# A change to a kernel

A Trainium2 kernel in raw Bass. Each change is traced through the code before it is run; then its result is given, and at the end why.

## The inputs

From the reference program:

~~~python
D_MODEL = 1024
BATCH = 1
SEQ = 512
DEPTH = 1
HG_HEADS = 4
HG_DK = 128
HG_DV = 128
HG_K = HG_HEADS * HG_DK
HG_V = HG_HEADS * HG_DV
HG_CHUNK = 64
NSA_HEADS = 8
NSA_KV = 2
NSA_DH = 64
NSA_HPG = NSA_HEADS // NSA_KV
NSA_Q = NSA_HEADS * NSA_DH
NSA_KVW = NSA_KV * NSA_DH
CMP_BLOCK = 32
CMP_STRIDE = 16
CMP_HID = 128
SEL_BLOCK = 64
SEL_TOPK = 8
WINDOW = 512
Q_BLOCK = 128
FORCE_BONUS = 1000.0
REL_BUCKETS = 32
REL_MAX_DIST = 1024
D_FF = 4 * D_MODEL
EPS = 1e-6
NEG_BIG = -1e30
_SPLITS = (HG_K, HG_K, HG_V, HG_V, NSA_Q, NSA_KVW, NSA_KVW, NSA_KVW, NSA_KVW, NSA_KVW, NSA_KVW, 3 * NSA_HEADS, D_MODEL, D_MODEL)
IN_COLS = sum(_SPLITS)
kernel_name = "hybrid_hgrn2_nsa_block"
_drawn_inputs = setup_inputs
def setup_inputs(seed: int = 0) -> dict:
    key = jax.random.key(seed)
    ks = jax.random.split(key, 17)
    f32 = jnp.float32
    def nrm(k, shape, scale):
        return jax.random.normal(k, shape, f32) * scale
    def gain(k, shape):
        return 1.0 + 0.02 * jax.random.normal(k, shape, f32)
    return {
        "x": nrm(ks[0], (BATCH, SEQ, D_MODEL), 1.0),
        "rel_bias": nrm(ks[1], (REL_BUCKETS, NSA_HEADS), 0.5),
        "hg_lb_logits": nrm(ks[2], (DEPTH, HG_K), 0.5),
        "norm_mix": gain(ks[3], (DEPTH, D_MODEL)),
        "w_in": nrm(ks[4], (DEPTH, D_MODEL, IN_COLS), D_MODEL ** -0.5),
        "hg_out_gain": gain(ks[5], (DEPTH, HG_DV)),
        "nsa_qk_gain": gain(ks[6], (DEPTH, 4, NSA_DH)),
        "cmp_pos": nrm(ks[7], (DEPTH, 2, CMP_BLOCK, NSA_DH), 0.02),
        "cmp_w1": nrm(ks[8], (DEPTH, 2, CMP_BLOCK * NSA_DH, CMP_HID), (CMP_BLOCK * NSA_DH) ** -0.5),
        "cmp_b1": nrm(ks[9], (DEPTH, 2, CMP_HID), 0.01),
        "cmp_w2": nrm(ks[10], (DEPTH, 2, CMP_HID, NSA_DH), CMP_HID ** -0.5),
        "w_branch_a": nrm(ks[11], (DEPTH, HG_V, D_MODEL), HG_V ** -0.5),
        "w_branch_b": nrm(ks[12], (DEPTH, NSA_Q, D_MODEL), NSA_Q ** -0.5),
        "w_out": nrm(ks[13], (DEPTH, D_MODEL, D_MODEL), D_MODEL ** -0.5),
        "norm_mlp": gain(ks[14], (DEPTH, D_MODEL)),
        "w_up": nrm(ks[15], (DEPTH, D_MODEL, D_FF), D_MODEL ** -0.5),
        "w_down": nrm(ks[16], (DEPTH, D_FF, D_MODEL), 0.5 * D_FF ** -0.5),
    }
def setup_inputs(seed=0):
    import zlib
    import numpy as np
    out = dict(_drawn_inputs(seed))
    spreads = {}
    factors = {'norm_mix': 3.583,
     'hg_out_gain': 7.643,
     'nsa_qk_gain': 8.0,
     'cmp_pos': 35.0,
     'cmp_b1': 57.837,
     'norm_mlp': 15.783,
     'rel_bias': 5.58}
    for name, (base, spread) in spreads.items():
        noise = np.random.default_rng([zlib.crc32(name.encode()), seed]).standard_normal(out[name].shape)
        drawn = base * np.exp(spread * noise) if base else spread * noise
        out[name] = jnp.asarray(drawn.astype(out[name].dtype))
    for name, factor in factors.items():
        out[name] = (out[name] * factor).astype(out[name].dtype)
    return out
~~~

## The kernel

This version passes the check below. Parts that the changes do not touch are left out, as marked.

~~~python
from contextlib import ExitStack
import numpy as np
import concourse.bass as bass
from concourse import mybir
F32 = mybir.dt.float32
F32R = mybir.dt.float32r
U8 = mybir.dt.uint8
ACT = mybir.ActivationFunctionType
ALU = mybir.AluOpType
AX_X = mybir.AxisListType.X
P = 128
D = 1024
S = 512
KT = D // P
ST = S // P
HG = 4
NH = 8
# ... lines 18 to 24 left out
NSPLIT = 2
# ... lines 26 to 28 left out
TW = 640
CHUNKS = [f"{a}{h}" for h in range(HG) for a in "fq"] + [f"i{c}" for c in range(4)]
# ... lines 31 to 38 left out
AT = {name: n for n, name in enumerate(CHUNKS)}
# ... lines 40 to 52 stand in the diff
        base = (nc.sbuf_base + 31) // 32 * 32
        def at(name, kb, shape, dt=F32):
            return nc.alloc_sbuf_tensor_at(name, shape, dt, offset=base + int(kb * 1024))
        def sem(name):
            return ctx.enter_context(nc.semaphore(name))
        ones = at("ones", 0, [P, P])
        pair_ones = at("pair_ones", 0.5, [P, P])
        ident = at("ident", 1, [P, P])
        mask = at("mask", 1.5, [P, 6 * 256], U8)
        mask_f = at("mask_f", 190.5, [P, 5 * 16 + 32])
        small = at("small", 3.75, [P, 128])
        g_mix, g_mlp = small[:, 0:8], small[:, 8:16]
# ... lines 65 to 70 stand in the diff
        wsp = at("wsp", 52.5, [P, 2, NSPLIT, CW], F32R)
# ... lines 72 to 78 stand in the diff
        f = at("f", 92.5, [P, HG, S])
        e = at("e", 100.5, [P, HG, S])
        tot = at("tot", 100.5, [P, HG * S])
        sc = at("sc", 108.5, [P, HG, 10, P])
        near = at("near", 156.5, [P, 16, 32])
        v_i = at("v_i", 128.5, [P, ST, S])
        gs = at("gs", 136.5, [P, HG, S])
        oahi = at("oahi", 144.5, [P, HG, S], F32R)
        oalo = at("oalo", 152.5, [P, HG, S], F32R)
        qn = at("qn", 160.5, [P, 4, S])
# ... lines 89 to 101 stand in the diff
        xsp = [at("xsp_k", 194.5, [P, 16, 2, 64], F32R), at("xsp_v", 148.5, [P, 16, 2, 64], F32R)]
        o_ring = at("o_ring", 190.5, [P, 2, S])
        p_ring = at("p_ring", 124.5, [P, 3, 2, S])
        p_last = [at("p_last0", 202.5, [P, S]), at("p_last1", 1.5, [P, S])]
# ... lines 106 to 112 stand in the diff
        ghi = at("ghi", 68.5, [P, KT, S], F32R)
        glo = at("glo", 84.5, [P, KT, S], F32R)
        r_ring = at("r_ring", 4.5, [P, 2, S])
        u_ring = at("u_ring", 8.5, [P, 2, S])
# ... lines 117 to 135 stand in the diff
        w_split = sem("w_split")
        w_open = sem("w_open")
# ... lines 138 to 144 stand in the diff
        bias_in = sem("bias_in")
        x_again = sem("x_again")
        set_up = sem("set_up")
        lines_copied = sem("lines_copied")
        y_read = sem("y_read")
        gs_raw = sem("gs_raw")
        free = [sem("bank0_read"), sem("bank1_read")]
        stat_in = sem("stat_in")
        stat_out = sem("stat_out")
        rs_ready = sem("rs_ready")
# ... lines 155 to 164 stand in the diff
        raw_placed, xf_clear = sem("raw_placed"), sem("xf_clear")
        sc_kept = [sem("sc_kept6"), sem("sc_kept7")]
        tok_copied = sem("tok_copied")
# ... lines 168 to 171 left out
        raw_copied = sem("raw_copied")
# ... lines 173 to 188 left out
        mix_f, mix_hi, mix_lo = sem("mix_f"), sem("mix_hi"), sem("mix_lo")
# ... lines 190 to 199 stand in the diff
        users += ["ga4", "ga5", "ga6", "ga7", "gb0", "gb1"]
        users += ["pad1"] * (len(users) % 2)
# ... lines 202 to 206 left out
        USE = {name: n for n, name in enumerate(users)}
        U0 = len(users)
        def bank_of(name):
            return bank[USE[name] % 2]
# ... lines 211 to 215 left out
        @block.sync
# ... lines 217 to 227 stand in the diff
            with sp.Fori(0, (N_CHUNKS - FIRST) // 4) as i:
                for j in range(4):
                    sp.wait_ge(w_split, 4 * i + (FIRST + j - NRAW + 1))
                    load(4 * i + (FIRST + j), (FIRST + j) % NRAW)
        @block.gpsimd
        def _(pool):
            def split(c, raw, two):
                pool.tensor_scalar(whi[:, two, :], wraw[:, raw, :], 1.0, 0.0, ALU.mult, ALU.add).then_inc(w_hi, 1)
                pool.wait_ge(w_hi, c + 1)
                pool.tensor_tensor(wlo[:, two, :], wraw[:, raw, :], whi[:, two, :].bitcast(F32),
                                   ALU.subtract).then_inc(w_split, 1)
            def split_straight(c):
                pool.wait_ge(w_landed[c % NRAW], 16 * (c // NRAW + 1))
# ... lines 241 to 253 stand in the diff
                n = (qb + 1) * P
# ... lines 255 to 275 left out
        def _(pe):
            def take(name):
                c = AT[name]
                pe.wait_ge(w_split, c + 1)
                return whi[:, c % NSPLIT, :], wlo[:, c % NSPLIT, :]
            def claim(name):
                n = USE[name]
                if n >= 2:
                    pe.wait_ge(free[n % 2], n // 2)
                return bank[n % 2]
            def three(out_, wh, wl, mh, ml, first, last):
                pe.matmul(out_, wh, mh, start=first, stop=False)
                pe.matmul(out_, wh, ml, start=False, stop=False)
                return pe.matmul(out_, wl, mh, start=False, stop=last)
            def project(name, hi=None, lo=None, each_k=None):
                hi = hhi if hi is None else hi
                lo = hlo if lo is None else lo
                wh, wl = take(name)
                to = claim(name)
                for k in range(KT):
                    if each_k is not None:
                        each_k(k)
                    c = slice(k * P, k * P + P)
# ... lines 299 to 319 stand in the diff
                    wh, wl = take(name)
                    for kk in range(nk):
                        c = slice(kk * cols, kk * cols + cols)
                        for t in range(ST):
                            to = bank[2 + t][:, 0:cols]
# ... lines 325 to 327 left out
                            last = pe.matmul(to, hl, wh[:, c], start=False, stop=k == KT - 1)
                        k += 1
# ... lines 330 to 335 stand in the diff
            def sc_bank():
# ... lines 337 to 341 left out
            def own(pair):
                to = None
                for h in (2 * pair, 2 * pair + 1):
                    pe.wait_ge(kq_ready, h + 1)
                    to = sc_bank() if to is None else to
# ... lines 347 to 354 left out
            def near_level(n):
                m = LEVELS[n]
                pe.wait_ge(decayed, n + 1)
                to = sc_bank()
# ... lines 359 to 621 left out
            for half in range(HALVES):
# ... lines 623 to 635 left out
                with pe.Fori(0, KT // 2) as i:
                    for j in range(2):
                        b = (r0 + j) % 2
                        pe.wait_ge(free[b], i + (r0 + j) // 2)
                        for part in range(2):
                            slot = (c0 + 2 * j + part) % NSPLIT
                            pe.wait_ge(w_split, 4 * i + (c0 + 2 * j + part + 1))
                            for k in range(8):
                                kk = 8 * part + k
                                if j == 0:
                                    pe.wait_ge(u_lo, half * UP_T + kk + 1)
                                c = slice(k * P, k * P + P)
                                last = three(bank[b][:], whi[:, slot, c], wlo[:, slot, c], uhi[:, kk, :],
                                             ulo[:, kk, :], kk == 0, kk == 15)
# ... lines 650 to 657 stand in the diff
            def link(ins):
                steps[0] += 1
                ins.then_inc(act_step, 1)
                act.wait_ge(act_step, steps[0])
            rs = [0]
            outs = [0]
# ... lines 664 to 723 stand in the diff
                        for a in range(2):
# ... lines 725 to 732 stand in the diff
                               ).then_inc(xc_hi, 1)
            blocks(0)
# ... lines 735 to 750 stand in the diff
                rows, c = slice(32 * j, 32 * j + 32), slice(32 * j, 32 * j + 32)
                last = act.activation(sc[rows, :, 0:4, c], near[rows, :, :].rearrange("p (h t) c -> p h t c", h=HG),
# ... lines 753 to 756 left out
            for n in range(2):
                act.wait_ge(sc_done, SC_128 + n + 1)
                act.activation(sc[:, 2 * n:2 * n + 2, 4:6, :].rearrange("p h b t -> p h (b t)"),
# ... lines 760 to 767 stand in the diff
                               scale=-2.0 * 0.7978845608028654).then_inc(cexp, 1)
            def copy_hidden(j):
                act.wait_ge(w_used, AT[f"c{j}1"] + 1)
# ... lines 771 to 802 stand in the diff
                act.wait_ge(o_done, h + 1)
                act.wait_ge(stat_out, 7 if h < 2 else 7 + h)
                act.activation(sq[:, h % 2, :], bank[2 + h][:], ACT.Square).then_inc(stat_in, 1)
            square_o(0)
# ... lines 807 to 816 stand in the diff
                act.wait_ge(oa_f, h + 1)
                act.activation(oahi[:, h, :], o_ring[:, h % 2, :], ACT.Copy).then_inc(oa_hi, 1)
# ... lines 819 to 836 stand in the diff
                if gi >= 2:
                    act.wait_ge(pv_done[0], 2 * (gi - 2) + qb // 2 + 1)
                to = (pt_low, pt_high)[qb // 2][gi % 2]
                c = qb % 2 * P
                act.activation(to[:, 0, 0:qb + 1, c:c + P], bank[4][:, 0:(qb + 1) * P].rearrange("p (k q) -> p k q", q=P),
                               ACT.Copy).then_inc(pt_ready[0], 1)
# ... lines 843 to 846 left out
            for t in range(NT + VALUES - 1):
                if LAG <= t < NT + LAG:
                    evacuate(t - LAG)
                if t < NT:
                    n = (t % 4 + 1) * P
                    for g in range(2):
                        act.wait_ge(s_shift[g], t + 1)
                        p_ = p_tile(t, g, n)
                        act.activation(p_, p_, ACT.Exp, scale=-1.0, bias=mins[:, t % 4, g:g + 1],
# ... lines 856 to 863 stand in the diff
                act.wait_ge(free[USE[name] % 2], USE[name] // 2 + 1)
# ... lines 865 to 868 left out
            for n in range(KT):
                act.wait_ge(mix_f, n + 1)
                act.activation(hhi[:, n, :], rstd[:, n % 2, :], ACT.Copy).then_inc(mix_hi, 1)
# ... lines 872 to 897 left out
        def _(dve):
            steps = [0]
            def link(ins):
                steps[0] += 1
                ins.then_inc(dve_step, 1)
                dve.wait_ge(dve_step, steps[0])
            def leave(ins, name):
                ins.then_inc(free[USE[name] % 2], 1)
            dve.memset(ones[:], 1.0).then_inc(set_up, 1)
            link(dve.memset(pair_ones[:], 0.0))
            dve.memset(pair_ones[0:64, 0:64], 1.0)
            dve.memset(eps, EPS)
# ... lines 910 to 951 stand in the diff
# ... lines 952 to 976 left out
            def keep_near(n):
                m = LEVELS[n]
                to = flat.rearrange("p (n two m) -> p n two m", two=2, m=m)
# ... lines 980 to 994 left out
            def norm(raw, gain):
                n = normed_n[0]
                dve.wait_ge(rs_ready, n + 2)
                dve.wait_ge(raw_copied, n + 1)
                link(dve.scalar_tensor_tensor(raw, raw, gain, rstd[:, (n + 1) % 2, :], ALU.mult, ALU.mult))
                dve.sem_inc(rs_used, 1)
                dve.sem_inc(normed, 1)
                normed_n[0] += 1
            def leave_stat(name):
                dve.sem_inc(free[USE[name] % 2], 1)
            def positions(j):
                pos_ = (pos_k, pos_v)[j]
                dve.wait_ge(raw_placed, j + 1)
                for g in range(2):
                    last = dve.tensor_tensor(xf[j][:, :, g, 0:NCMP], xf[j][:, :, g, 0:NCMP],
# ... lines 1010 to 1012 left out
            def blocks_low(j):
# ... lines 1014 to 1027 stand in the diff
                if n < 5:
                    keep_near(n)
                if n == 5:
                    keep_32()
# ... lines 1032 to 1048 stand in the diff
                link(dve.tensor_tensor(t_, u_, u_, ALU.mult))
                link(dve.tensor_scalar(t_, t_, 0.044715, 1.0, ALU.mult, ALU.add))
                link(dve.tensor_tensor(t_, t_, u_, ALU.mult))
                link(dve.tensor_scalar(t_, t_, -50.0, None, ALU.max))
                dve.sem_inc(csum, 1)
                dve.wait_ge(cexp, j + 1)
# ... lines 1055 to 1060 stand in the diff
            for g in range(2):
                rows = slice(64 * g, 64 * g + 64)
                last = dve.scalar_tensor_tensor(kcn[rows, :], hid[rows, 0, 32 * g:32 * g + 32], g_kc[rows, :],
                                                rs_[rows, 32 * g:32 * g + 32], ALU.mult, ALU.mult)
# ... lines 1065 to 1070 stand in the diff
            link(dve.tensor_copy(vc[:].rearrange("p g d -> p (g d)"), bank_of("cmp_v")[:, 0:P]))
            dve.sem_inc(vc_ready, 1)
            leave_stat("cmp_v")
            def oa_low(h):
                dve.wait_ge(oa_hi, h + 1)
# ... lines 1076 to 1081 stand in the diff
                if h >= 2:
                    dve.wait_ge(oa_lo, h - 1)
                link(dve.tensor_tensor(o_, bank[2 + h][:], rstd[:, h % 2, :], ALU.mult))
                dve.sem_inc(rs_used, 1)
                dve.sem_inc(o_free, 1)
                dve.tensor_tensor(o_, o_, gs[:, h, :], ALU.mult).then_inc(oa_f, 1)
# ... lines 1088 to 1093 left out
            def c_shift(qb):
# ... lines 1095 to 1102 left out
                for g in range(2):
                    hs = slice(4 * g, 4 * g + 4)
                    last = dve.tensor_tensor(
# ... lines 1106 to 1112 left out
            def c_weight(qb):
# ... lines 1114 to 1118 left out
                link(dve.reciprocal(wc, sumc))
                link(dve.tensor_tensor(wc, wc, okc, ALU.mult))
# ... lines 1121 to 1129 stand in the diff
                dve.wait_ge(s_done[g], t + 1)
                if t >= 4:
                    dve.wait_ge(t_done[g], t - 3)
                dve.tensor_tensor_reduce(
                    out=p_tile(t, g, n), in0=score_bank(t, g)[:, 0:n], in1=bias[:, 4 * g + gi // 2, S - n:S],
                    scale=1.0, scalar=3.0e38, op0=ALU.add, op1=ALU.min, accum_out=mins[:, t % 4, g:g + 1]
# ... lines 1136 to 1139 left out
            def evacuate(t):
# ... lines 1141 to 1144 left out
                to = (pt_low, pt_high)[qb // 2][gi % 2]
# ... lines 1146 to 1152 left out
            for t in range(NT + VALUES):
# ... lines 1154 to 1159 left out
                if LAG <= t < NT + LAG:
# ... lines 1161 to 1166 stand in the diff
                    dve.sem_inc(free[1], N_PADS)
            def mix_low(n):
                dve.wait_ge(mix_hi, n + 1)
                dve.tensor_tensor(hlo[:, n, :], rstd[:, n % 2, :], hhi[:, n, :].bitcast(F32),
                                  ALU.subtract).then_inc(mix_lo, 1)
            for n in range(KT):
# ... lines 1173 to 1176 left out
                for j in range(2):
                    dve.tensor_tensor(gates[:, j, n, :], gates[:, j, n, :], bank[2 + (2 * n + j) % 4][:],
                                      ALU.mult).then_inc(y_read, 1)
                dve.wait_ge(y_read, 2 * n + 2)
                dve.tensor_tensor(rstd[:, n % 2, :], gates[:, 0, n, :], gates[:, 1, n, :], ALU.add).then_inc(mix_f, 1)
                if n:
                    mix_low(n - 1)
# ... lines 1184 to 1190 stand in the diff
                dve.wait_ge(w_used, AT[f"wo{n}"] + 1)
                link(dve.tensor_tensor(x2[:, n, :], x2[:, n, :], bank_of(f"wo{n}")[:], ALU.add))
                dve.sem_inc(x2_ready, 1)
# ... lines 1194 to 1238 left out
    oh = np.zeros((33, TW), np.float32)
# ... lines 1240 to 1253 left out
    hq, hf_, hi, hg, nq, kc, vc, ks, vs, kw, vw, ng, ga, gb = (
        w_in[:, offs[n]:offs[n + 1]] for n in range(14))
# ... lines 1256 to 1274 left out
        for half in range(2):
# ... lines 1276 to 1286 left out
    at = N_STRAIGHT
    for half in range(HALVES):
# ... lines 1289 to 1299 left out
    w2 = inputs["cmp_w2"][0]
# ... lines 1301 to 1327 left out
~~~

## The check

Each version is built for the chip and then run in the instruction-level simulator with its race detector on. The run must end, and the outputs must be finite and agree with the reference within bounds. A version can fail by a data race, a semaphore race, a deadlock, NaN or inf, wrong values, a read of memory that it has not written, or a refusal by the build. The simulator fills memory that was never written with NaN and refuses most reads of bytes that still belong to an earlier tile.

## Change 1, to the kernel above

~~~diff
--- before.py
+++ after.py
@@ -40,13 +40,13 @@
 FIRST = N_CHUNKS % 4 + 4
 POOL_FIRST = N_CHUNKS % 4 + 48
 SMALL = 55
-N_CONSTS = 6
+N_CONSTS = 5
 NT = 32
 LAG = 3
 VALUES = LAG + 2
-GB_AFTER = {1: "gb2", 7: "gb3", 13: "gb4", 19: "gb5", 25: "gb6", 33: "gb7"}
+GB_AFTER = {1: "gb2", 7: "gb3", 13: "gb4", 19: "gb5", 30: "gb6", 33: "gb7"}
 MCOLS = 280
-FOLD_KB = 206
+WARM = 16
 NM = [3, 3, 2]
 def build_block(nc, xT, w, oh, masks, ident_in, small_in, w2, rel, scratch, skewed, out):
     with ExitStack() as ctx:
@@ -65,6 +65,7 @@
         g_hg, g_q, g_kc, g_ks, g_kw, b1_k, b1_v = (small[:, n:n + 1] for n in range(16, 23))
         pos_k, pos_v = small[:, 23:39], small[:, 39:55]
         eps = small[:, 64:65]
+        r_tok, minus_r_tok = small[:, 68:72], small[:, 72:76]
         hhi = at("hhi", 4.5, [P, KT, S], F32R)
         hlo = at("hlo", 20.5, [P, KT, S], F32R)
         wraw = at("wraw", 36.5, [P, NRAW, CW])
@@ -72,7 +73,6 @@
         whi, wlo = wsp[:, 0], wsp[:, 1]
         x0 = at("x0", 68.5, [P, KT, S])
         xsq = at("xsq", 84.5, [P, KT, S])
-        hf = at("hf", 100.5, [P, 4, S])
         q_raw = at("q_raw", 68.5, [P, HG, S])
         q_dec = at("q_dec", 76.5, [P, HG, S])
         k_dec = at("k_dec", 84.5, [P, HG, S])
@@ -89,13 +89,16 @@
         ksn = at("ksn", 168.5, [P, S])
         kwn = at("kwn", 170.5, [P, S])
         v_sw = at("v_sw", 172.5, [P, ST, 256])
+        kc_raw = at("kc_raw", 176.5, [P, S])
+        vc_raw = at("vc_raw", 178.5, [P, S])
         sq = at("sq", 180.5, [P, 2, S])
         rstd = at("rstd", 184.5, [P, 2, S])
         tmp = at("tmp", 188.5, [P, S])
         oblo = at("oblo", 190.5, [P, 4, S], F32R)
         pt_low = [at("pt_low0", 186.5, [P, 2, 2, 256]), at("pt_low1", 198.5, [P, 2, 2, 256])]
         pt_high = [at("pt_high0", 116.5, [P, 2, 4, 256]), at("pt_high1", 178.5, [P, 2, 4, 256])]
-        cst = at("cst", 204.5, [P, 384])
+        cst = at("cst", 204.5, [P, 336])
+        rx = at("rx", 205.8125, [P, S])
         gates = at("gates", 68.5, [P, 2, KT, S])
         bias = at("bias", 100.5, [P, NH, S])
         xf = [at("xf_k", 190.5, [P, 16, 2, 32]), at("xf_v", 144.5, [P, 16, 2, 32])]
@@ -106,7 +109,7 @@
         obhi = at("obhi", 136.5, [P, 4, S], F32R)
         vc = at("vc", 176.5, [P, 2, DH])
         pc = at("pc", 177, [P, 256])
-        pcT = [at("pcT0", 98.5, [P, S]), at("pcT1", 205.25, [P, S])]
+        pcT = [at("pcT0", 96.5, [P, S]), at("pcT1", 98.5, [P, S])]
         x2 = at("x2", 100.5, [P, KT, S])
         uhi = at("uhi", 116.5, [P, UP_T, S], F32R)
         ulo = at("ulo", 148.5, [P, UP_T, S], F32R)
@@ -117,19 +120,19 @@
         t_ring = at("t_ring", 12.5, [P, 2, S])
         gate3 = cst[:, 0:96].rearrange("p (t c) -> p t c", t=ST)
         sums = cst[:, 96:104].rearrange("p (r g) -> p r g", r=4)
-        rinv = cst[:, 112:120].rearrange("p (r g) -> p r g", r=4)
+        rinv = cst[:, 104:112].rearrange("p (r g) -> p r g", r=4)
         mins = small[:, 80:88].rearrange("p (r g) -> p r g", r=4)
-        mc, sumc, okc = (cst[:, n:n + 8] for n in (136, 144, 160))
-        wcs = [cst[:, 152:160], small[:, 96:104]]
-        w2_k, w2_v = cst[:, 168:296], cst[:, 296:360]
+        mc, sumc, okc = (cst[:, n:n + 8] for n in (112, 120, 128))
+        wcs = [cst[:, 136:144], small[:, 96:104]]
+        w2_k, w2_v = cst[:, 144:272], cst[:, 272:336]
         relx = at("relx", 198.5, [33, NH])
         ohs = at("ohs", 199.5, [33, TW])
         line = at("line", 202.5, [NH, TW - 128])
         line2 = at("line2", 198.75, [NH, 128])
         hid = at("hid", 202.5, [P, 8, 64])
         gel = [hid[:, 6, :], hid[:, 4, :]]
-        fold = at("fold", FOLD_KB, [P, 64])
-        hraw = at("hraw", FOLD_KB + 0.25, [P, 256])
+        fold = at("fold", 3, [P, 64])
+        hraw = at("hraw", 178.5, [P, 256])
         kcn = at("kcn", 4.25, [P, 32])
         bank = [ctx.enter_context(nc.psum_tensor(f"bank{n}", [P, 512], F32)) for n in range(8)]
         w_landed = [sem(f"w_landed{n}") for n in range(NRAW)]
@@ -138,7 +141,7 @@
         w_hi = sem("w_hi")
         w_used = sem("w_used")
         x_in = [sem(f"x_in{n}") for n in range(4)]
-        consts_in = sem("consts_in")
+        consts_in, small_landed = sem("consts_in"), sem("small_landed")
         bias_line = sem("bias_line")
         line_out = sem("line_out")
         skew_out = sem("skew_out")
@@ -155,10 +158,13 @@
         rs_used = sem("rs_used")
         act_step = sem("act_step")
         dve_step = sem("dve_step")
-        hf_ready, h_hi = sem("hf_ready"), sem("h_hi")
-        lo_ready = [sem("lo_even"), sem("lo_odd")]
+        x_hi, x_lo, h_hi = sem("x_hi"), sem("x_lo"), sem("h_hi")
+        half_split = sem("half_split")
+        tok_stat, tok_rs = sem("tok_stat"), sem("tok_rs")
+        first_out, gs_out = sem("first_out"), sem("gs_out")
+        blocks_in = sem("blocks_in")
         g_lo = sem("g_lo")
-        f_exp, q_copied, kq_ready = sem("f_exp"), sem("q_copied"), sem("kq_ready")
+        f_exp, kq_ready = sem("f_exp"), sem("kq_ready")
         decayed = sem("decayed")
         sc_done = sem("sc_done")
         near_placed = sem("near_placed")
@@ -190,10 +196,8 @@
         x2_ready, x2_sq, sq_sum = sem("x2_ready"), sem("x2_sq"), sem("sq_sum")
         relu_d, u_t, u_f, u_hi, u_lo = (sem(n) for n in ("relu_d", "u_t", "u_f", "u_hi", "u_lo"))
         y_ready, y_out = sem("y_ready"), sem("y_out")
-        users = []
-        for h in range(HG):
-            users += [f"f{h}", f"q{h}"]
-        users = ["stat_x"] + users + ["kc", "vc", "ks", "kw", "st_ks", "nq0", "st_kw", "nq1", "st_q0", "nq2", "st_q1",
+        users = ["f2", "q2", "f3", "q3"]
+        users = users + ["kc", "vc", "ks", "kw", "st_ks", "nq0", "st_kw", "nq1", "st_q0", "nq2", "st_q1",
                  "nq3", "st_q2", "st_q3", "g0", "g1", "g2", "cmp_k", "g3", "st_kc", "ga0", "st_o0", "cmp_v"]
         for h in range(1, HG):
             users += [f"ga{h}", f"st_o{h}"]
@@ -217,11 +221,10 @@
         def _(sp):
             def load(c, slot):
                 sp.dma_start(wraw[:, slot, :], w[c]).then_inc(w_landed[slot], 16)
+            load(0, 0)
             for n in range(4):
                 sp.dma_start(x0[:, 2 * n:2 * n + 2, :], xT[:, 2 * n:2 * n + 2, :]).then_inc(x_in[n], 16)
-                if n >= 2:
-                    load(n - 2, n - 2)
-            for c in range(2, FIRST):
+            for c in range(1, FIRST):
                 if c >= NRAW:
                     sp.wait_ge(w_split, c - NRAW + 1)
                 load(c, c % NRAW)
@@ -241,13 +244,20 @@
                 if c >= NSPLIT:
                     pool.wait_ge(w_used, c - NSPLIT + 1)
                 split(c, c % NRAW, c % NSPLIT)
-            for c in range(AT["gb2"] + 1):
+            split_straight(0)
+            pool.wait_ge(w_landed[1], 16)
+            for half in range(2):
+                c = slice(512 * half, 512 * half + 512)
+                pool.tensor_scalar(whi[:, 1, c], wraw[:, 1, c], 1.0, 0.0, ALU.mult, ALU.add).then_inc(
+                    half_split, 1)
+                pool.wait_ge(half_split, 2 * half + 1)
+                pool.tensor_tensor(wlo[:, 1, c], wraw[:, 1, c], whi[:, 1, c].bitcast(F32), ALU.subtract).then_inc(
+                    half_split, 1)
+            pool.wait_ge(half_split, 4)
+            pool.sem_inc(w_hi, 1)
+            pool.sem_inc(w_split, 1)
+            for c in range(2, AT["gb2"] + 1):
                 split_straight(c)
-                if c == NSPLIT - 1:
-                    for k in range(1, KT, 2):
-                        pool.wait_ge(h_hi, k + 1)
-                        pool.tensor_tensor(hlo[:, k, :], hf[:, k % 4, :], hhi[:, k, :].bitcast(F32),
-                                           ALU.subtract).then_inc(lo_ready[1], 1)
             def scale(t):
                 gi, qb = divmod(t, 4)
                 i, b = divmod(gi, 2)
@@ -299,21 +309,49 @@
                     last = three(to[:], wh[:, c], wl[:, c], hi[:, k, :], lo[:, k, :], k == 0, k == KT - 1)
                 last.then_inc(w_used, 1)
             stats = [0]
-            def stat(name, matrix, squares, n=S):
+            def stat(name, matrix, squares, n=S, to=None):
                 stats[0] += 1
                 pe.wait_ge(stat_in, stats[0])
-                to = claim(name)
+                to = claim(name) if to is None else to
                 pe.matmul(to[:, 0:n], matrix, squares, start=True, stop=True).then_inc(stat_out, 1)
+            def first_projection(n, each_k):
+                if n == 1:
+                    wh, wl = whi[:, 1, :], wlo[:, 1, :]
+                else:
+                    wh, wl = take(CHUNKS[n])
+                for k in range(KT):
+                    each_k(k)
+                    c = slice(k * P, k * P + P)
+                    last = three(bank[n][:], wh[:, c], wl[:, c], hhi[:, k, :], hlo[:, k, :], k == 0, k == KT - 1)
+                last.then_inc(w_used, 1)
+            def x_split(k):
+                pe.wait_ge(x_lo, k + 1)
+            def w_half(k):
+                if k % 4 == 0:
+                    pe.wait_ge(half_split, 2 * (k // 4) + 2)
+            def x_stat(k):
+                if k != 2:
+                    return
+                stat("stat_x", ones[:], xsq[:, 0, :], to=bank[5])
+                for t in range(ST):
+                    last = pe.matmul(bank[4][:, 2 * t:2 * t + 2], xsq[:, 0, t * P:t * P + P], ones[:, 0:2],
+                                     start=True, stop=True)
+                last.then_inc(tok_stat, 1)
             pe.wait_ge(set_up, 3)
-            stat("stat_x", ones[:], xsq[:, 0, :])
+            for n in range(WARM):
+                pe.matmul(bank[7][:, 0:P], ones[:], ones[:], start=True, stop=True)
+            first_projection(0, x_split)
+            first_projection(1, w_half)
             pe.wait_ge(consts_in, 16 * N_CONSTS)
-            pe.matmul(bank[2][0:NH, 0:512], relx[:], ohs[:, 0:512], start=True, stop=True).then_inc(bias_line, 1)
-            pe.matmul(bank[3][0:NH, 0:P], relx[:], ohs[:, 512:TW], start=True, stop=True).then_inc(bias_line, 1)
-            def h_split(k):
-                pe.wait_ge(lo_ready[k % 2], k // 2 + 1)
-            for h in range(HG):
-                project(f"f{h}", each_k=h_split if h == 0 else None)
-                project(f"q{h}")
+            pe.matmul(bank[6][0:NH, 0:512], relx[:], ohs[:, 0:512], start=True, stop=True).then_inc(bias_line, 1)
+            pe.matmul(bank[7][0:NH, 0:P], relx[:], ohs[:, 512:TW], start=True, stop=True).then_inc(bias_line, 1)
+            first_projection(2, x_stat)
+            first_projection(3, lambda k: None)
+            for h in range(2, HG):
+                for n, name in enumerate((f"f{h}", f"q{h}")):
+                    if h == 2:
+                        pe.wait_ge(first_out, n + 1)
+                    project(name)
             def token_major(names, tiles, cols):
                 k = 0
                 for name, nk in zip(names, tiles):
@@ -330,6 +368,8 @@
                     last.then_inc(w_used, 1)
                     yield
             pe.wait_ge(lines_copied, 2)
+            pe.wait_ge(first_out, 4)
+            pe.wait_ge(tok_rs, 2)
             for _ in token_major([f"i{c}" for c in range(4)], [2] * 4, 512):
                 pass
             sc_banks = [0]
@@ -650,8 +690,9 @@
                             last.then_inc(w_used, 1)
         @block.scalar
         def _(act):
-            for dst, src in ((small[:, 0:SMALL], small_in), (relx[0:32, :], rel), (ohs[:], oh),
-                             (ident[:], ident_in), (cst[:, 168:360], w2), (mask_f[:], masks)):
+            act.dma_start(small[:, 0:SMALL], small_in).then_inc(small_landed, 16)
+            for dst, src in ((relx[0:32, :], rel), (ohs[:], oh),
+                             (ident[:], ident_in), (cst[:, 144:336], w2), (mask_f[:], masks)):
                 act.dma_start(dst, src).then_inc(consts_in, 16)
             act.preload_act_table_set("natural_log_exp_and_others")
             steps = [0]
@@ -664,60 +705,55 @@
             def inverse_rms(name, dim, n=S):
                 outs[0] += 1
                 act.wait_ge(stat_out, outs[0])
-                to = rstd[:, rs[0] % 2, 0:n]
+                to = rstd[:, rs[0] % 2, 0:n] if name != "stat_x" else rx[:]
+                source = bank_of(name) if name != "stat_x" else bank[5]
                 if rs[0] >= 2:
                     act.wait_ge(rs_used, rs[0] - 1)
-                link(act.activation(to, bank_of(name)[:, 0:n], ACT.Ln, scale=1.0 / dim, bias=eps))
+                link(act.activation(to, source[:, 0:n], ACT.Ln, scale=1.0 / dim, bias=eps))
                 act.activation(to, to, ACT.Exp, scale=-0.5).then_inc(rs_ready, 1)
                 rs[0] += 1
                 return to
+            act.wait_ge(small_landed, 16)
             for n in range(4):
                 act.wait_ge(x_in[n], 16)
+                for k in (2 * n, 2 * n + 1):
+                    act.activation(hhi[:, k, :], x0[:, k, :], ACT.Copy, scale=g_mix[:, k:k + 1]).then_inc(x_hi, 1)
+            for n in range(4):
                 act.activation(xsq[:, 2 * n:2 * n + 2, :], x0[:, 2 * n:2 * n + 2, :], ACT.Square).then_inc(x2_sq, 1)
             act.wait_ge(set_up, 3)
-            inverse_rms("stat_x", D)
-            for k in range(KT):
-                act.wait_ge(hf_ready, k + 1)
-                act.activation(hhi[:, k, :], hf[:, k % 4, :], ACT.Copy).then_inc(h_hi, 1)
             act.wait_ge(bias_line, 2)
-            act.activation(line[:], bank[2][0:NH, 0:512], ACT.Copy, scale=-1.0).then_inc(lines_copied, 1)
-            act.activation(line2[:], bank[3][0:NH, 0:P], ACT.Copy, scale=-1.0).then_inc(lines_copied, 1)
+            act.activation(line[:], bank[6][0:NH, 0:512], ACT.Copy, scale=-1.0).then_inc(lines_copied, 1)
+            act.activation(line2[:], bank[7][0:NH, 0:P], ACT.Copy, scale=-1.0).then_inc(lines_copied, 1)
             act.wait_ge(lines_copied, 2)
             act.dma_start(scratch[:, 0:512], line[:]).then_inc(line_out, 16)
             act.dma_start(scratch[:, 512:TW], line2[:]).then_inc(line_out, 16)
+            inverse_rms("stat_x", D)
+            act.wait_ge(tok_stat, 1)
+            link(act.activation(r_tok, bank[4][:, 0:2 * ST:2], ACT.Ln, scale=1.0 / D, bias=eps))
+            act.activation(r_tok, r_tok, ACT.Exp, scale=-0.5).then_inc(tok_rs, 1)
+            act.wait_ge(tok_rs, 1)
+            act.activation(minus_r_tok, r_tok, ACT.Copy, scale=-1.0).then_inc(tok_rs, 1)
+            act.wait_ge(tok_rs, 2)
             for h in range(HG):
-                act.wait_ge(w_used, AT[f"f{h}"] + 1)
-                if h == 0:
-                    for parity in range(2):
-                        act.wait_ge(lo_ready[parity], KT // 2)
-                link(act.activation(e[:, h, :], bank_of(f"f{h}")[:], ACT.Exp, scale=-1.0))
-                act.sem_inc(free[USE[f"f{h}"] % 2], 1)
-                act.sem_inc(f_exp, 1)
-                act.wait_ge(w_used, AT[f"q{h}"] + 1)
-                link(act.activation(q_raw[:, h, :], bank_of(f"q{h}")[:], ACT.Copy))
-                act.sem_inc(free[USE[f"q{h}"] % 2], 1)
-                act.sem_inc(q_copied, 1)
+                act.wait_ge(first_out, 2 * h + 1)
+                act.activation(e[:, h, :], e[:, h, :], ACT.Exp, scale=-1.0).then_inc(f_exp, 1)
             act.wait_ge(line_out, 32)
             act.dma_start(skewed, bass.AP(tensor=scratch.tensor, offset=P - 1, ap=[[TW, NH], [-1, P], [1, S]])
                           ).then_inc(skew_out, 16)
             act.wait_ge(w_used, AT["i3"] + 1)
             for t in range(ST):
-                act.activation(v_i[:, t, :], bank[2 + t][:], ACT.Copy).then_inc(tok_copied, 1)
+                act.activation(v_i[:, t, :], bank[2 + t][:], ACT.Copy, scale=r_tok[:, t:t + 1]).then_inc(tok_copied, 1)
             squares = [0]
-            def raw_and_square(name, raw):
-                act.wait_ge(w_used, AT[name] + 1)
-                act.activation(raw, bank_of(name)[:], ACT.Copy).then_inc(raw_copied, 1)
+            def square(raw):
+                act.wait_ge(raw_copied, squares[0] + 1)
                 if squares[0] >= 2:
                     act.wait_ge(stat_out, squares[0])
-                link(act.activation(sq[:, squares[0] % 2, :], bank_of(name)[:], ACT.Square))
-                act.sem_inc(free[USE[name] % 2], 1)
-                act.sem_inc(stat_in, 1)
+                act.activation(sq[:, squares[0] % 2, :], raw, ACT.Square).then_inc(stat_in, 1)
                 squares[0] += 1
             def blocks(j):
-                name = ("kc", "vc")[j]
+                raw = (kc_raw, vc_raw)[j]
                 act.wait_ge(xf_clear, 1)
-                act.wait_ge(w_used, AT[name] + 1)
-                raw = bank_of(name)
+                act.wait_ge(blocks_in, j + 1)
                 for par in range(2):
                     for g in range(2):
                         v = raw[64 * g:64 * g + 64, :].rearrange("p (n b two) -> p b n two", b=8, two=2)
@@ -725,8 +761,6 @@
                             last = act.activation(xf[j][64 * par:64 * par + 64, 8 * a:8 * a + 8, g, 0:NCMP],
                                                   v[:, :, a:a + NCMP, par], ACT.Copy)
                 last.then_inc(raw_placed, 1)
-                act.wait_ge(raw_placed, j + 1)
-                act.sem_inc(free[USE[name] % 2], 1)
             def block_high(j):
                 act.wait_ge(xc_f, j + 1)
                 act.activation(xsp[j][:, :, 0, :], xf[j][:].rearrange("p n g c -> p n (g c)"), ACT.Copy
@@ -735,16 +769,16 @@
             blocks(1)
             block_high(0)
             block_high(1)
-            raw_and_square("ks", ksn[:])
-            raw_and_square("kw", kwn[:])
+            square(ksn[:])
+            square(kwn[:])
             inverse_rms("st_ks", DH)
-            raw_and_square("nq0", qn[:, 0, :])
+            square(qn[:, 0, :])
             inverse_rms("st_kw", DH)
-            raw_and_square("nq1", qn[:, 1, :])
+            square(qn[:, 1, :])
             inverse_rms("st_q0", DH)
-            raw_and_square("nq2", qn[:, 2, :])
+            square(qn[:, 2, :])
             inverse_rms("st_q1", DH)
-            raw_and_square("nq3", qn[:, 3, :])
+            square(qn[:, 3, :])
             act.wait_ge(sc_kept[0], 4)
             act.wait_ge(sc_kept[1], 3)
             for j in range(4):
@@ -760,8 +794,9 @@
                                bank[6 + n][:].rearrange("p (h t) -> p h t", h=2), ACT.Copy).then_inc(sc_kept[n], 1)
             act.wait_ge(w_used, AT["m2"] + 1)
             for t in range(ST):
-                act.activation(v_sw[:, t, :], bank[2 + t][:, 0:256], ACT.Copy)
-                act.activation(gate3[:, t, :], bank[2 + t][:, 256:MCOLS], ACT.Exp, scale=-1.0).then_inc(tok_copied, 1)
+                act.activation(v_sw[:, t, :], bank[2 + t][:, 0:256], ACT.Copy, scale=r_tok[:, t:t + 1])
+                act.activation(gate3[:, t, :], bank[2 + t][:, 256:MCOLS], ACT.Exp, scale=minus_r_tok[:, t:t + 1]
+                               ).then_inc(tok_copied, 1)
             def gelu_exp(j):
                 act.wait_ge(csum, j + 1)
                 act.activation(hid[:, 3 * j + 2, :], hid[:, 3 * j + 1, :], ACT.Exp,
@@ -771,32 +806,19 @@
                 if j:
                     act.wait_ge(folded, j)
                 act.activation(hraw[:], bank[4 + j][:, 0:256], ACT.Copy).then_inc(hraw_ready, 1)
-            def copy_g(h):
-                name = f"g{h}"
-                act.wait_ge(w_used, AT[name] + 1)
-                link(act.activation(gs[:, h, :], bank_of(name)[:], ACT.Copy))
-                act.sem_inc(free[USE[name] % 2], 1)
             def copy_256(h):
                 act.wait_ge(sc_done, SC_128 + 2 + h + 1)
                 act.activation(sc[:, h, 6:10, :].rearrange("p b t -> p (b t)"), bank[6 + h if h < 2 else h][:],
                                ACT.Copy).then_inc(sc_kept[h % 2], 1)
-            def copy_gate(name):
-                act.wait_ge(w_used, AT[name] + 1)
-                act.activation(gates[:, "ab".index(name[1]), int(name[2]), :], bank_of(name)[:], ACT.Copy
-                               ).then_inc(free[USE[name] % 2], 1)
-            copy_g(0)
             for h in range(HG):
                 copy_256(h)
-            copy_g(1)
             copy_hidden(0)
             gelu_exp(0)
-            copy_g(2)
             act.wait_ge(cmp_out, 1)
             link(act.activation(hid[:, 0, :], bank_of("cmp_k")[:, 0:64], ACT.Copy))
             link(act.activation(hid[:, 7, :], bank_of("cmp_k")[:, 0:64], ACT.Square))
             act.sem_inc(free[USE["cmp_k"] % 2], 1)
             act.sem_inc(stat_in, 1)
-            copy_g(3)
             copy_hidden(1)
             inverse_rms("st_kc", DH, 64)
             def square_o(h):
@@ -807,10 +829,10 @@
             square_o(1)
             gelu_exp(1)
             act.wait_ge(decayed, 9)
+            act.wait_ge(gs_out, HG)
             act.activation(e[:], gs[:], ACT.Sigmoid).then_inc(g_sig, 1)
             act.preload_act_table_set("natural_log_exp_and_others")
             for h in range(HG):
-                copy_gate(f"ga{h}")
                 inverse_rms(f"st_o{h}", P)
                 if h < 2:
                     square_o(h + 2)
@@ -819,18 +841,15 @@
                 if h == 0:
                     act.wait_ge(skew_out, 16)
                     act.dma_start(bias[:], skewed.rearrange("h p u -> p h u")).then_inc(bias_in, 16)
-            copy_gate("ga4")
             for qb in range(ST):
                 act.wait_ge(cs_shift, qb + 1)
                 nc_ = 8 * qb + 7
                 pcv = pc[:].rearrange("p (h c) -> p h c", h=NH)[:, :, 0:nc_]
                 act.activation(pcv, pcv, ACT.Exp, scale=-1.0).then_inc(cp_ready, 1)
-                copy_gate(("ga5", "ga6", "ga7", "gb0")[qb])
                 act.wait_ge(cpT_done, qb + 1)
                 for g in range(2):
                     last = act.activation(pcT[g][:, qb * P:qb * P + P], bank[4][:, g * P:g * P + P], ACT.Copy)
                 last.then_inc(cpT_copied, 1)
-            copy_gate("gb1")
             def evacuate(t):
                 gi, qb = divmod(t, 4)
                 act.wait_ge(t_done[0], t + 1)
@@ -856,8 +875,6 @@
                                        accum_out=sums[:, t % 4, g:g + 1]).then_inc(p_exp, 1)
                 if t >= VALUES + 6 and (t - VALUES - 6) % 8 == 0:
                     out_high((t - VALUES - 6) // 8)
-                if t in GB_AFTER:
-                    copy_gate(GB_AFTER[t])
             act.wait_ge(p_exp, 2 * NT)
             act.dma_start(x2[:], xT).then_inc(x_again, 16)
             for name in ("gb6", "gb7"):
@@ -910,42 +927,55 @@
             dve.memset(pair_ones[64:128, 64:128], 1.0).then_inc(set_up, 1)
             dve.memset(relx[32:33, :], -BIG).then_inc(set_up, 1)
             link(dve.memset(sc[:, :, 0:4, :], 0.0))
+            dve.wait_ge(small_landed, 16)
+            for k in range(KT):
+                dve.wait_ge(x_hi, k + 1)
+                dve.scalar_tensor_tensor(hlo[:, k, :], x0[:, k, :], g_mix[:, k:k + 1], hhi[:, k, :].bitcast(F32),
+                                         ALU.mult, ALU.subtract).then_inc(x_lo, 1)
             for n in range(1, 4):
                 dve.wait_ge(x2_sq, n + 1)
                 link(dve.tensor_tensor(xsq[:, 0:2, :], xsq[:, 0:2, :], xsq[:, 2 * n:2 * n + 2, :], ALU.add))
             dve.tensor_tensor(xsq[:, 0, :], xsq[:, 0, :], xsq[:, 1, :], ALU.add).then_inc(stat_in, 1)
             dve.wait_ge(consts_in, 16 * N_CONSTS)
-            def low(k):
-                dve.wait_ge(h_hi, k + 1)
-                dve.tensor_tensor(hlo[:, k, :], hf[:, k % 4, :], hhi[:, k, :].bitcast(F32),
-                                  ALU.subtract).then_inc(lo_ready[0], 1)
-            dve.wait_ge(rs_ready, 1)
-            dve.sem_inc(free[USE["stat_x"] % 2], 1)
-            for k in range(KT):
-                if k >= 4:
-                    dve.wait_ge(lo_ready[k % 2], (k - 4) // 2 + 1)
-                dve.scalar_tensor_tensor(hf[:, k % 4, :], x0[:, k, :], g_mix[:, k:k + 1], rstd[:, 0, :], ALU.mult,
-                                         ALU.mult).then_inc(hf_ready, 1)
-                if k % 2:
-                    low(k - 1)
-            dve.wait_ge(hf_ready, KT)
-            dve.sem_inc(rs_used, 1)
+            def first_output(n, to):
+                dve.wait_ge(w_used, n + 1)
+                dve.tensor_tensor(to, bank[n][:], rx[:], ALU.mult).then_inc(first_out, 1)
+            def scaled(name, to):
+                dve.wait_ge(w_used, AT[name] + 1)
+                link(dve.tensor_tensor(to, bank_of(name)[:], rx[:], ALU.mult))
+                dve.sem_inc(free[USE[name] % 2], 1)
             dve.tensor_tensor(fold[:], ident[:, 0:64], ident[:, 64:P], ALU.add).then_inc(set_up, 1)
             link(dve.tensor_scalar(g_q, g_q, -(DH ** -0.5), None, ALU.mult))
             dve.tensor_copy(mask[:, 0:5 * 256].rearrange("p (l t c) -> p l t c", l=5, t=16),
                             mask_f[:, 0:5 * 16].rearrange("p (l one c) -> p l one c", l=5, one=1)
                             .broadcast_to([P, 5, 16, 16]))
-            dve.memset(near[:], 0.0)
             link(dve.tensor_copy(mask[:, 5 * 256:].rearrange("p (t c) -> p t c", t=8),
                                  mask_f[:, 5 * 16:].rearrange("p (one c) -> p one c", one=1)
                                  .broadcast_to([P, 8, 32])))
-            for h in range(HG):
+            def start_head(h):
                 dve.wait_ge(f_exp, h + 1)
                 link(dve.tensor_scalar(f[:, h, :], e[:, h, :], BIG, 1.0, ALU.min, ALU.add))
                 link(dve.reciprocal(f[:, h, :], f[:, h, :]))
                 link(dve.scalar_tensor_tensor(k_dec[:, h, :], e[:, h, :], BIG, f[:, h, :], ALU.min, ALU.mult))
-                dve.wait_ge(q_copied, h + 1)
+                dve.wait_ge(first_out, 2 * h + 2)
                 dve.tensor_tensor(q_dec[:, h, :], q_raw[:, h, :], f[:, h, :], ALU.mult).then_inc(kq_ready, 1)
+            dve.wait_ge(rs_ready, 1)
+            dve.sem_inc(rs_used, 1)
+            for h in range(2):
+                first_output(2 * h, e[:, h, :])
+                first_output(2 * h + 1, q_raw[:, h, :])
+            start_head(0)
+            scaled("f2", e[:, 2, :])
+            dve.sem_inc(first_out, 1)
+            start_head(1)
+            scaled("q2", q_raw[:, 2, :])
+            dve.sem_inc(first_out, 1)
+            scaled("f3", e[:, 3, :])
+            dve.sem_inc(first_out, 1)
+            start_head(2)
+            scaled("q3", q_raw[:, 3, :])
+            dve.sem_inc(first_out, 1)
+            start_head(3)
             dve.wait_ge(kq_ready, HG)
             dve.sem_inc(decayed, 1)
             flat = near[:].rearrange("p x c -> p (x c)")
@@ -1014,14 +1044,21 @@
                 dve.wait_ge(xc_hi, j + 1)
                 dve.tensor_tensor(xsp[j][:, :, 1, :], xf[j][:].rearrange("p n g c -> p n (g c)"),
                                   xsp[j][:, :, 0, :].bitcast(F32), ALU.subtract).then_inc(xc_lo, 1)
+            def raw(name, to, done):
+                scaled(name, to)
+                dve.sem_inc(done, 1)
+            link(dve.memset(near[:], 0.0))
             dve.memset(xf[0][:], 0.0)
             dve.memset(xf[1][:], 0.0).then_inc(xf_clear, 1)
+            raw("kc", kc_raw[:], blocks_in)
             keep_own(0)
             positions(0)
+            raw("vc", vc_raw[:], blocks_in)
             keep_own(1)
             positions(1)
             blocks_low(0)
             blocks_low(1)
+            raw("ks", ksn[:], raw_copied)
             for n in range(7):
                 dve.wait_ge(sc_done, SC_LEVEL[n])
                 advance(n)
@@ -1032,17 +1069,22 @@
                 if n == 6:
                     keep_64()
                 if n >= 1:
-                    name, raw, gain = (("st_ks", ksn[:], g_ks), ("st_kw", kwn[:], g_kw), ("st_q0", qn[:, 0, :], g_q),
+                    name, raw_, gain = (("st_ks", ksn[:], g_ks), ("st_kw", kwn[:], g_kw), ("st_q0", qn[:, 0, :], g_q),
                                        ("st_q1", qn[:, 1, :], g_q), ("st_q2", qn[:, 2, :], g_q),
                                        ("st_q3", qn[:, 3, :], g_q))[n - 1]
-                    norm(raw, gain)
+                    norm(raw_, gain)
                     leave_stat(name)
+                if n < 5:
+                    raw(("kw", "nq0", "nq1", "nq2", "nq3")[n], (kwn[:], *(qn[:, i, :] for i in range(4)))[n], raw_copied)
             dve.wait_ge(sc_done, SC_128 + 2)
             advance(7)
             dve.wait_ge(tok_copied, 8)
             link(dve.tensor_scalar(gate3, gate3, 1.0, None, ALU.add))
             link(dve.reciprocal(gate3, gate3))
-            for j in range(2):
+            def gate_g(h):
+                scaled(f"g{h}", gs[:, h, :])
+                dve.sem_inc(gs_out, 1)
+            def gelu(j):
                 u_, t_, e_ = (hid[:, 3 * j + n, :] for n in range(3))
                 dve.wait_ge(folded, j + 1)
                 link(dve.tensor_scalar(u_, bank[4 + j][:, 256:320], (b1_k, b1_v)[j], None, ALU.add))
@@ -1055,6 +1097,11 @@
                 link(dve.tensor_scalar(e_, e_, 1.0, None, ALU.add))
                 link(dve.reciprocal(e_, e_))
                 dve.tensor_tensor(gel[j], u_, e_, ALU.mult).then_inc(gel_ready, 1)
+            gate_g(0)
+            gate_g(1)
+            gelu(0)
+            gate_g(2)
+            gate_g(3)
             dve.wait_ge(rs_ready, 8)
             leave_stat("st_kc")
             rs_ = rstd[:, 7 % 2, 0:64]
@@ -1065,6 +1112,10 @@
             link(last)
             dve.sem_inc(rs_used, 1)
             dve.sem_inc(kcn_ready, 1)
+            gelu(1)
+            def gate(name):
+                scaled(name, gates[:, "ab".index(name[1]), int(name[2]), :])
+            gate("ga0")
             dve.wait_ge(g_sig, 1)
             link(dve.scalar_tensor_tensor(gs[:], gs[:], g_hg, e[:], ALU.mult, ALU.mult))
             dve.wait_ge(cmp_out, 2)
@@ -1076,6 +1127,8 @@
                 dve.tensor_tensor(oalo[:, h, :], o_ring[:, h % 2, :], oahi[:, h, :].bitcast(F32),
                                   ALU.subtract).then_inc(oa_lo, 1)
             for h in range(HG):
+                if h:
+                    gate(f"ga{h}")
                 dve.wait_ge(rs_ready, 9 + h)
                 leave_stat(f"st_o{h}")
                 o_ = o_ring[:, h % 2, :]
@@ -1121,9 +1174,12 @@
                 g3 = gate3[:, qb, :].rearrange("p (h c) -> p h c", c=3)
                 link(dve.tensor_tensor(by_head(wc), by_head(wc), g3[:, :, 0:1], ALU.mult))
                 dve.tensor_tensor(pcv, pcv, by_head(wc).broadcast_to([P, NH, nc_]), ALU.mult).then_inc(cp_scaled, 1)
+            gate("ga4")
             for qb in range(ST):
                 c_shift(qb)
                 c_weight(qb)
+                gate(("ga5", "ga6", "ga7", "gb0")[qb])
+            gate("gb1")
             def shift(t, g):
                 gi, qb = divmod(t, 4)
                 n = (qb + 1) * P
@@ -1161,6 +1217,8 @@
                     evacuate(t - LAG)
                 if t >= VALUES + 7 and (t - VALUES - 7) % 8 == 0:
                     out_low((t - VALUES - 7) // 8)
+                if t in GB_AFTER:
+                    gate(GB_AFTER[t])
                 if t == NT:
                     dve.wait_ge(s_shift[0], NT)
                     dve.wait_ge(s_shift[1], NT)
@@ -1184,7 +1242,7 @@
             mix_low(KT - 1)
             dve.wait_ge(x_again, 16)
             def g_low(n):
-                dve.wait_ge(h_hi, KT + n + 1)
+                dve.wait_ge(h_hi, n + 1)
                 dve.scalar_tensor_tensor(glo[:, n, :], x2[:, n, :], g_mlp[:, n:n + 1], ghi[:, n, :].bitcast(F32),
                                          ALU.mult, ALU.subtract).then_inc(g_lo, 1)
             for n in range(KT):
~~~

### Trace

1. The hunks in order.
- Constants: `N_CONSTS` 6→5, gb6 moved from t=25 to t=30, `FOLD_KB` dropped, `WARM` added.
- Memory: `r_tok`/`minus_r_tok` in `small`; `hf` gone; `kc_raw`, `vc_raw`, `rx` new; `cst` shrinks to 336; `pcT` moves to 96.5/98.5; `fold` to 3; `hraw` to 178.5; `cst` fields repacked.
- Semaphores: `small_landed`, `x_hi`, `x_lo`, `half_split`, `tok_stat`, `tok_rs`, `first_out`, `gs_out`, `blocks_in` replace `hf_ready`, `lo_ready`, `q_copied`.
- `users` loses stat_x, f0, q0, f1, q1.
- SP loads chunk 0 first. Pool splits chunk 1 in halves and no longer writes `hlo`.
- PE projects unnormalised x into banks 0–3, with stats in banks 5 and 4.
- ACT writes `hhi` from x0 and loses its raw projection copies.
- DVE multiplies projections by `rx`; gates and g move to DVE; `g_low` waits n+1.

2. Space. `cst` starts at 204.5 KiB = 209408 B; 336 floats are 1344 B, ending at 210752 = 205.8125 KiB, exactly where `rx` starts. `rx` ends at 212800. The Trainium skill gives about 208 KiB = 212992 B usable, leaving 192 B for the rounded `nc.sbuf_base`, whose value is not printed. It fits if that base is small.

3. New overlaps. `mask` is 1536 B, 1.5–3.0; `fold` is 3–3.25; `small` begins at 3.75. `p_last1` (1.5–3.5) covers `fold` but belongs to the attention, after folding. `kc_raw` 176.5–178.5 starts where `v_sw` ends; `vc` and `pc` reuse it after `cmp_v`. `hraw` 178.5–179.5 covers `vc_raw`. Its last reader is ACT's `blocks(1)`, whose `raw_placed` feeds `positions(1)`, `xc_f` and `block_high(1)`, ahead of `copy_hidden(0)`. Closed there.

4. `cst` fields: gate3 0–96, sums –104, rinv –112, mc –120, sumc –128, okc –136, wcs –144, w2_k –272, w2_v –336. They are disjoint, and the DMA lands in 144:336. Five DMAs increment `consts_in`, matching `N_CONSTS`; `small` has its own semaphore, waited on by ACT and DVE.

5. Start-up. ACT writes `hhi[k]`, `x_hi` k+1; DVE writes `hlo[k]`, `x_lo` k+1; PE waits `x_lo` k+1 for k=0, 4, 7 alike. The chunk 1 halves give `half_split` 1, 2, 3, 4. PE waits 2 at k=0 and 4 at k=4, covering columns 0–511 and 512–1023. Could the second half's `tensor_scalar` supply the 2 before the first subtract? Each Pool core works in order and an instruction completes after all eight, so no. `w_hi` and `w_split` rise only after `half_split` 4, so chunk 2's wait for `w_hi` 3 still needs its own increment.

6. Do the new writes hit live bytes? `q_raw[0]` covers `x0[:,0]`; DVE writes it after `rs_ready` 1, which follows all squares and both x splits. `k_dec[0]` covers `xsq[:,0]`, read by the stat and token-stat matmuls; `start_head(0)` waits `f_exp` 1, which ACT gives after `tok_stat`. Both are ordered.

7. PSUM. Banks 0–3 hold f0, q0, f1, q1. f2 enters bank 0 after `first_out` 1 and q2 bank 1 after 2. f3 (USE 2) waits `free[0]` 1, raised by `scaled("f2")`. The i tiles use banks 2–5 after `first_out` 4 and `tok_rs` 2, so ACT has read banks 4 and 5. Bias lines sit in banks 6 and 7, released by `lines_copied` 2. The token matmuls each start and stop in disjoint columns, so cleared bits lose no sum.

8. `first_out`: four from `first_output`, then f2=5, q2=6, f3=7, q3=8. ACT waits 1, 3, 5, 7; `start_head` waits 2, 4, 6, 8. Every one is reachable in DVE's order: `start_head(1)` needs 4 and precedes q2; `start_head(2)` needs 6 with 7 already given.

9. Scaling. Column-token outputs use `rx`; token-row outputs v_i and v_sw use `r_tok`; gate3 uses `exp(-r·x)`. Every printed projection of x is scaled once. kc and vc are scaled before positions are added. `rx` is no ring slot, yet `rs[0]` still counts it, so st_ks takes `rstd[1]`, as `norm`'s `(n+1)%2` expects.

10. Bank users now: kc4, vc5, ks6, kw7, st_ks8, nq0 9, st_kw10, nq1 11, …, st_q3 17. nq0 waits for kw, freed at the end of DVE's n=0 after `SC_LEVEL[0]`. nq1 waits for nq0, freed at n=1, where st_kw already needed st_ks left. The pattern holds to nq3, freed at n=4 ahead of st_q3. Whether PE issues own and near level 0 before nq0 is in left-out lines.

11. In-place norm: could DVE overwrite `ksn` while ACT squares it? `norm` waits `rs_ready` n+2, which follows the stat of that square. Ordered.

12. Middle. g0 18, g1 19, g2 20, cmp_k 21, g3 22, st_kc 23, ga0 24, st_o0 25, cmp_v 26, ga1 27. cmp_v waits for ga0; DVE drains ga0 after `gelu(1)` and before its `cmp_out` 2 wait. ga1 waits for st_o0, left at h=0; `gate("ga1")` comes at h=1. ga7 (36) waits for ga5, drained after `c_weight(0)`. No cycle appears. `gs_out` reaches 4 before ACT's sigmoid, which DVE awaits only later.

13. Parity. The list through gb1 has 39 names, so `pad1` now exists at index 39, in bank 1. Its release seems to be `dve.sem_inc(free[1], N_PADS)` at t=NT. `N_PADS` and the order of the later users are left out. If gb2 onward take bank 0 with pads between, none of these gb projections waits on `free[1]` in between.

14. `gates` spans 68.5–100.5; gb6 is 96.5–98.5, exactly `pcT0`, and gb7 is `pcT1`. Does a late compressed-value matmul still read `pcT0` when DVE writes gb6 at t=30? The write waits `w_used` for gb6, and PE matmuls complete in program order, so every read issued before that projection is covered. Head index 3 begins at tile 24, whose values follow at about step 29, so the move from 25 to 30 fits these lifetimes. PE's position of the read is left out. At 96.5 the earlier owner `f[2]` is dead after the decays.

15. Tail. `h_hi` no longer gets eight early increments and `g_low` drops its KT offset; the counts agree. The final ACT waits on `free` for gb6 and gb7 are fed by DVE's `scaled`.

16. No fault is found in the printed lines. Remaining risks, in order: gb6 over `pcT0`, the new `pad1`, and 192 B of headroom. The riskiest access is gb6's write, closed by `dve.wait_ge(w_used, AT[name] + 1)` if PE issues its `pcT` reads first. The forecast is a pass, with a data race as the main alternative.

Verdict before the run: it passes the check (chance of passing: 75 in 100).

### Result

The version passed the check. It also gave the right result on a Trainium2 chip.

## Why change 1 passed

A near version deadlocked:

~~~text
DeadlockException: Deadlock detected!
simulate(): machine quiescent with 54 timeline(s) still parked — deadlock:
  core 0 I-3282: parked on SemWait { wait: SyncWait { sync_type: semaphore, id: 124, ant_name: Some("bank1_read"), wait_mode: sem_ge_imm, wait_value: Some(27), wait_reg: None }, receive_overhead_ns: 29 }
  core 0 I-3299: parked on Devi
~~~

From that version to this one:

~~~diff
--- before.py
+++ after.py
@@ -1243,5 +1243,5 @@
             dve.wait_ge(x_again, 16)
             def g_low(n):
-                dve.wait_ge(h_hi, KT + n + 1)
+                dve.wait_ge(h_hi, n + 1)
                 dve.scalar_tensor_tensor(glo[:, n, :], x2[:, n, :], g_mlp[:, n:n + 1], ghi[:, n, :].bitcast(F32),
                                          ALU.mult, ALU.subtract).then_inc(g_lo, 1)
~~~

The change takes the first eight increments off `h_hi`. Before it, ACT's `hhi` copies of the input gave `.then_inc(h_hi, 1)` `KT` = 8 times, so `g_low` had to wait for `KT + n + 1`, values 9 to 16. Now those splits raise `x_hi`, and no printed line of the start-up touches `h_hi`. What remains is the later split that fills `ghi`; its incrementing line is left out, but the old threshold of 16 implies eight increments there. The count therefore runs 1 to 8, and `dve.wait_ge(h_hi, n + 1)` matches it one for one.

The near version differs only in that wait. Its `g_low(0)` asks for 9, which eight increments cannot reach, so DVE stops for ever, with everything after it in its in-order queue. The message names `bank1_read` at 27, which is `free[1]`. DVE releases banks, so this is likely a claim of bank 1 waiting behind the stuck `g_low`. The message prints neither that instruction's engine nor the wait on `h_hi`, and its second entry is cut off. The deciding rule comes from the code: a threshold must not exceed the increments its semaphore still receives.

The trace in hindsight. The forecast was right. Step 15 decided it: `h_hi` loses eight early increments and `g_low` loses its `KT` offset. The recounts hold: `rx` ends at 212800 B, 192 B below 212992, and there are 39 names through `gb1`, so `pad1` sits at index 39. The build settles the headroom of step 2, and the pass settles in the simulator the own and near order of step 10, the `pad1` release of step 13 and the `gb6` over `pcT0` order of step 14. Those steps rested on left-out lines or an unprinted base, and so did step 15 for the later increments of `h_hi`. Step 15 gave the decisive count one short line, and step 16 did not list it among the risks.

To carry over. When a change moves some increments of a reused semaphore to a new name, recount what the old one still receives and check each later wait that carried an offset for the moved ones.
